# A change to a kernel

A Trainium2 kernel in Tile. Each change is traced through the code before it is run; then its result is given, and at the end why.

## The inputs

From the reference program:

~~~python
D_MODEL = 2048
BATCH = 1
SEQ = 1024
DEPTH = 1
ATTN_HEAD_DIM = 64
ATTN_WIDTH = D_MODEL // 2
ATTN_HEADS = ATTN_WIDTH // ATTN_HEAD_DIM
ATTN_KV_HEADS = ATTN_HEADS // 4
ATTN_GROUP = ATTN_HEADS // ATTN_KV_HEADS
ATTN_KV_COLS = ATTN_KV_HEADS * ATTN_HEAD_DIM
WINDOW = 128
BLOCK = 128
HALO = -(-WINDOW // BLOCK)
N_BUCKETS = 32
MAX_DISTANCE = 128
RET_WIDTH = D_MODEL - ATTN_WIDTH
RET_HEADS = 8
RET_VAL_DIM = RET_WIDTH // RET_HEADS
RET_KEY_DIM = RET_VAL_DIM // 2
RET_QK_COLS = RET_HEADS * RET_KEY_DIM
CHUNK = 128
ROPE_BASE = 10000.0
MIX_WIDTH = ATTN_WIDTH + RET_WIDTH
SPLIT_SIZES = (ATTN_WIDTH, ATTN_KV_COLS, ATTN_KV_COLS, ATTN_WIDTH,
               RET_QK_COLS, RET_QK_COLS, RET_WIDTH, RET_WIDTH)
IN_WIDTH = sum(SPLIT_SIZES)
EPS = 1e-6
kernel_name = 'hymba_swa_retention_block'
_drawn_inputs = setup_inputs
def setup_inputs(seed: int = 0) -> dict:
    key = jax.random.key(seed)
    ks = jax.random.split(key, 12)
    f32 = jnp.float32
    x = jax.random.normal(ks[0], (BATCH, SEQ, D_MODEL), f32)
    norm_w = 1.0 + 0.02 * jax.random.normal(ks[1], (DEPTH, D_MODEL), f32)
    w_in = jax.random.normal(ks[2], (DEPTH, D_MODEL, IN_WIDTH), f32) * D_MODEL ** -0.5
    attn_sink = 0.5 * jax.random.normal(ks[3], (DEPTH, ATTN_HEADS), f32)
    rel_bias = 0.1 * jax.random.normal(ks[4], (N_BUCKETS, ATTN_HEADS), f32)
    attn_out_norm_w = 1.0 + 0.02 * jax.random.normal(ks[5], (DEPTH, ATTN_WIDTH), f32)
    scales = jnp.log(2.0 ** (5.0 + jnp.arange(RET_HEADS, dtype=f32)) - 1.0)
    ret_decay_fwd = scales[None] + 0.05 * jax.random.normal(ks[6], (DEPTH, RET_HEADS), f32)
    ret_decay_bwd = scales[None] + 0.05 * jax.random.normal(ks[7], (DEPTH, RET_HEADS), f32)
    ret_gn_w = 1.0 + 0.02 * jax.random.normal(ks[8], (DEPTH, RET_WIDTH), f32)
    w_out = jax.random.normal(ks[9], (DEPTH, MIX_WIDTH, D_MODEL), f32) * MIX_WIDTH ** -0.5
    final_norm_w = 1.0 + 0.02 * jax.random.normal(ks[10], (D_MODEL,), f32)
    return {'x': x, 'norm_w': norm_w, 'w_in': w_in, 'attn_sink': attn_sink,
            'rel_bias': rel_bias, 'attn_out_norm_w': attn_out_norm_w,
            'ret_decay_fwd': ret_decay_fwd, 'ret_decay_bwd': ret_decay_bwd,
            'ret_gn_w': ret_gn_w, 'w_out': w_out, 'final_norm_w': final_norm_w}
def setup_inputs(seed=0):
    import zlib
    import numpy as np
    out = dict(_drawn_inputs(seed))
    spreads = {}
    factors = {'attn_sink': 8.0, 'attn_out_norm_w': 7.398, 'ret_gn_w': 8.0, 'final_norm_w': 2.863}
    for name, (base, spread) in spreads.items():
        noise = np.random.default_rng([zlib.crc32(name.encode()), seed]).standard_normal(out[name].shape)
        drawn = base * np.exp(spread * noise) if base else spread * noise
        out[name] = __import__('jax').numpy.asarray(drawn.astype(out[name].dtype))
    for name, factor in factors.items():
        out[name] = (out[name] * factor).astype(out[name].dtype)
    return out
~~~

## The kernel

This version passes the check below. Parts that the changes do not touch are left out, as marked.

~~~python
from collections import deque
from contextlib import ExitStack
import concourse.bass as bass
import concourse.tile as tile
from concourse import mybir
from concourse._compat import with_exitstack
from concourse.masks import make_identity
F32 = mybir.dt.float32
F32R = mybir.dt.float32r
AF = mybir.ActivationFunctionType
ALU = mybir.AluOpType
PSUM = bass.MemoryType.PSUM
DRAM = bass.MemoryType.DRAM
S, D, E = 1024, 2048, 5632
NK = D // 128
NT = S // 128
EPS = 1e-6
ATT, RET = 0, 1024
STD = [("ka", 0), ("va", 0), ("qa", 0), ("qa", 1), ("qa", 2), ("qa", 3)]
FAST = []
for _p in range(4):
    FAST += [("qk", _p), ("vr", _p)]
    FAST += [("ga", 2 * _p), ("ga", 2 * _p + 1)] if _p < 2 else []
FAST += [("gr", _p) for _p in range(4)]
NS, NF = len(STD), len(FAST)
W_STD = 8 * NS
@with_exitstack
def hybrid_block(ctx: ExitStack, tc: tile.TileContext, a: dict, out: bass.AP):
    nc = tc.nc
    V, A, G, T, SP = nc.vector, nc.scalar, nc.gpsimd, nc.tensor, nc.sync
    dram = ctx.enter_context(tc.tile_pool(name="dram", bufs=1, space=DRAM))
    gd = dram.tile([2048, S], F32, name="gd")
    md = dram.tile([2048, S], F32, name="md")
    mpd = dram.tile([8, 128, 2, S], F32, name="mpd")
    kd = dram.tile([256, S], F32, name="kd")
    vd = dram.tile([4, 128, 8, 64], F32, name="vd")
    br = dram.tile([16, 512], F32, name="br")
    bd = dram.tile([16, 128, 512], F32, name="bd")
    dd = dram.tile([8, 128, 128], F32, name="dd")
    qdd = dram.tile([4, 128, 2, 128], F32, name="qdd")
    rbd = dram.tile([128, S], F32, name="rbd")
    qsd = dram.tile([8, 2, 128, S], F32, name="qsd")
    cd = dram.tile([2, 28, 128, S], F32, name="cd")
    yd = dram.tile([NF, 4, 128, 512], F32, name="yd")
    rqk = dram.tile([4, 2, 128, S], F32, name="rqk")
    vrd = dram.tile([4, 128, 8, 256], F32, name="vrd")
    cp = ctx.enter_context(tc.tile_pool(name="const", bufs=1))
    hp = ctx.enter_context(tc.tile_pool(name="h", bufs=1))
    wp = ctx.enter_context(tc.tile_pool(name="w", bufs=1))
    com = ctx.enter_context(tc.tile_pool(name="com", bufs=1))
    ps = ctx.enter_context(tc.tile_pool(name="ps", bufs=1, space=PSUM))
    ph_ctx = ctx.enter_context(ExitStack())
    stp = ph_ctx.enter_context(tc.tile_pool(name="start", bufs=1))
    hT = hp.tile([128, 28, 1024], F32R, name="hT")
    ident = cp.tile([128, 128], F32, name="ident")
    nw = cp.tile([128, NK], F32, name="nw")
    ew = cp.tile([128, 16], F32, name="ew")
    nsink = cp.tile([128, 16], F32, name="nsink")
    sink = cp.tile([128, 16], F32, name="sink")
    kdec = cp.tile([128, 16], F32, name="kdec")
    cdec = cp.tile([128, 16], F32, name="cdec")
    rcol = cp.tile([128, 8], F32, name="rcol")
    mhalf = cp.tile([128, 8], F32, name="mhalf")
    ones = cp.tile([128, 2], F32, name="ones")
    cnt = [0]
    phase = [stp]
    def nm(p):
        cnt[0] += 1
        return f"{p}{cnt[0]}"
    pend, given, serial = deque(), {}, {}
    def out_of(pool, shape, dt, tag, bufs):
        n = given[tag] = given.get(tag, -1) + 1
        last = max((k for k, x in enumerate(pend) if x[2][0] == tag and x[2][1] <= n - bufs), default=-1)
        for _ in range(last + 1):
            pend.popleft()[1]()
        t = pool.tile(shape, dt, tag=tag, name=nm(tag + "_"), bufs=bufs)
        serial[t.name] = (tag, n)
        return t
    def store(dst, src, t, then=None, delay=5):
        def go():
            SP.dma_start(dst, src)
            if then is not None:
                then()
        pend.append((pt[0] + delay, go, serial[t.name]))
    def flush(everything=False):
        while pend and (everything or pend[0][0] <= pt[0]):
            pend.popleft()[1]()
    def t2(dt=F32):
        return out_of(com, [128, 512], dt, "t2", 6)
    def et_(tag):
        return out_of(com, [128, 512], F32, tag, 2 if tag == "e12" else 1)
    def rt(dt):
        return wp.tile([128, 512], dt, tag="r", name=nm("r"), bufs=8)
    def wpair(i):
        return tuple(wp.tile([128, 512], F32R, tag=t, name=nm(t), bufs=3) for t in ("wh", "wl"))
    def small(k, tag, bufs=1):
        return phase[0].tile([128, k], F32, tag=tag, name=nm(tag), bufs=bufs)
    def psum(tag, bufs):
        return ps.tile([128, 512], F32, tag=tag, name=nm("ps" + tag), bufs=bufs)
    def pS():
        return psum("S", 2)
    def pT():
        return psum("T", 1)
    def pO():
        return psum("O", 1)
    def pM():
        return [psum("Ma", 2), psum("Ma", 2), psum("Mb", 2), psum("Mb", 2)]
    def tt(eng, o, x, y, op):
        eng.tensor_tensor(o, x, y, op)
    def stt(eng, o, x, s, y, op0, op1):
        eng.scalar_tensor_tensor(o, x, s, y, op0, op1)
    def split(o_hi, o_lo, x, eng=None):
        A.copy(o_hi, x)
        tt(eng or V, o_lo, x, o_hi.bitcast(F32), ALU.subtract)
    def rsqrt_small(v, k, tag, bufs=1):
        y = small(k, tag + "y", bufs)
        t = small(k, tag + "t", bufs)
        tt(G, y, v, mhalf[:, :k], ALU.pow)
        tt(V, t, v, y, ALU.mult)
        tt(V, t, t, y, ALU.mult)
        V.tensor_scalar(t, t, -0.5, 1.5, ALU.mult, ALU.add)
        return y, t
    def col_to_rows(col, dst):
        for h in range(2):
            p = pS()
            for i in range(4):
                c = 4 * h + i
                T.matmul(
                    p[:, 128 * i : 128 * i + 128],
                    col[:, c : c + 1].to_broadcast([128, 128]),
                    ident,
                    start=(i == 0),
                    stop=True,
                    skip_group_check=True,
                )
            A.copy(dst[h], p)
    wraw, wsp = {}, {}
    n_w = [W_STD]
    def w_src(i):
        if i >= W_STD:
            return a["w_out"][(i - W_STD) % 64]
        u, j = divmod(i, 8)
        return a["w_in"][8 * u + (j + 7) % 8 if u == NS - 1 else i]
    def w_load(i):
        if i < n_w[0] and i not in wraw and i not in wsp:
            r = et_(("e11", "e21")[i % 2] if i < W_STD else ("e11", "e22", "e21", "e12")[i % 4])
            SP.dma_start(r, w_src(i))
            wraw[i] = r
    def w_split(i):
        if i < n_w[0] and i not in wsp:
            hi, lo = wpair(i)
            split(hi, lo, wraw.pop(i), G if i < W_STD else V)
            wsp[i] = (hi, lo)
# ... lines 154 to 173 left out
    def point():
        pt[0] += 1
        flush()
        if pt[0] >= due[0]:
            due[0] = max(due[0], pt[0] - 1) + pace[0]
            pump(jobs, 1)
        pump(post, 1)
        if pt[0] >= adue[0]:
            adue[0] = max(adue[0], pt[0] - 1) + apace[0]
            pump(aux, 1)
    def drain(queue, until):
        while until not in done:
            if not queue:
                flush(True)
                if until is None or until in done:
                    return
            g, _ = queue[0]
            try:
                queue[0] = (g, next(g))
            except StopIteration:
                queue.popleft()
    xraw, xrest = {}, {}
    def t4():
        return stp.tile([128, 1024], F32, tag="t4", name=nm("t4_"), bufs=5)
    def x_load(k):
        if k < NK:
            xraw[k] = t4()
            if k:
                SP.dma_start(xraw[k], a["xT"][k])
            else:
                for z in range(2):
                    SP.dma_start(xraw[k][:, 512 * z : 512 * z + 512], a["xT"][k][:, 512 * z : 512 * z + 512])
    def hx(k, part, c0, c1):
        if k < 14:
            return hT[:, 2 * k + part, c0:c1]
        z = c0 // 512
        return xrest[k, part, z][:, c0 - 512 * z : c1 - 512 * z]
# ... lines 211 to 227 left out
    def setup():
        make_identity(nc, ident)
        SP.dma_start(ew, a["ew"])
        sb = a["attn_sink"]
        SP.dma_start(sink, bass.AP(tensor=sb.tensor, offset=sb.offset, ap=[[0, 128], [1, 16]]))
        G.memset(mhalf, -0.5)
        V.tensor_scalar(ew, ew, 0.5, None, ALU.mult)
        V.tensor_scalar(nsink, sink, -1.0, None, ALU.mult)
        yield
# ... lines 237 to 249 left out
    def bias_copies(g):
        yield ready("rows")
        for h in range(4 * g, 4 * g + 4):
            r = t2()
            b0 = br[h : h + 1, 0:512]
            SP.dma_start(r, bass.AP(tensor=b0.tensor, offset=b0.offset, ap=[[0, 128], [1, 512]]))
            yield
            yield
            store(bd[h], r, r, (lambda: done.add(("bias", g))) if h % 4 == 3 else None, 1)
            yield
# ... lines 260 to 280 left out
        for _ in range(7):
# ... lines 282 to 345 left out
    def combine(ph):
        loaded = {}
        def load(j):
            loaded[j] = [t4() for _ in range(2)]
            for y in range(2):
                SP.dma_start(loaded[j][y], a["xT"][8 * ph + 4 * y + j])
# ... lines 352 to 355 left out
        for j in range(4):
            b = []
            for y in range(2):
                k = 8 * ph + 4 * y + j
                for z in range(2):
                    b.append(loaded[j][y][:, 512 * z : 512 * z + 512])
                    stt(V, b[-1], b[-1], nw[:, k : k + 1], rb[z], ALU.mult, ALU.mult)
            b11, b12, b21, b22 = b
            def row(p, t):
                c = out_of(stp, [128, 1024], F32R, "crow", 4)
                split(c[:, 0:512], c[:, 512:1024], t)
                last = (lambda: done.add(("built", ph))) if (j, p) == (3, 5) else None
                store(cd[ph, 4 * p + j], c.bitcast(F32), c, last)
            row(0, b11)
            yield
            tt(V, b11, b12, b11, ALU.subtract)
            row(3, b11)
            yield
            tt(V, b12, b22, b12, ALU.subtract)
            row(4, b12)
            yield
            tt(V, b11, b22, b11, ALU.subtract)
            row(2, b11)
            yield
            row(6, b22)
            yield
            row(1, b21)
            yield
            tt(V, b21, b21, b11, ALU.subtract)
            row(5, b21)
            if j + 2 < 4:
                load(j + 2)
            yield
    def k_post(tiles):
        while "rb" not in done:
            yield
        for b, t in enumerate(tiles):
            et, hf = b // 2, b % 2
            stt(V, t, t, 0.125, rb[hf], ALU.mult, ALU.mult)
            store(kd[128 * et : 128 * et + 128, 512 * hf : 512 * hf + 512], t, t)
            yield
    def q_post(i, tiles):
# ... lines 398 to 410 left out
    def attn_job(g):
        att = phase[0]
        def k4(dt):
            return att.tile([128, 1024], dt, tag="k4", name=nm("k4_"), bufs=3)
        kh, kl, vs = k4(F32R), k4(F32R), k4(F32R)
        bias, qj, P, PT, st = {}, {}, {}, {}, {}
        def load_bias(h):
            bias[h] = att.tile([128, 384], F32, tag="bias", name=nm("bias"), bufs=3)
            b0 = bd[4 * g + h : 4 * g + h + 1, 0:1, 127:128]
            SP.dma_start(bias[h], bass.AP(tensor=b0.tensor, offset=b0.offset, ap=[[511, 128], [1, 384]]))
        def q_load(b2):
            pr, n = divmod(2 * b2, 8)
            q = att.tile([128, 2, 256], F32R, tag="qj", name=nm("qj"), bufs=2)
            for part in range(2):
                src = qsd[2 * g + pr, part, :, 128 * n : 128 * n + 256]
                SP.dma_start(q[64 * part : 64 * part + 64].bitcast(F32), src.rearrange("(c d) t -> d c t", c=2))
            qj[b2] = q
# ... lines 428 to 431 left out
        for hf in range(2):
# ... lines 433 to 435 left out
            raws.append(kr)
        vr = t2()
        SP.dma_start(vr, vd[g].rearrange("p t d -> p (t d)"))
        yield
        for hf in range(2):
            split(kh[:, 512 * hf : 512 * hf + 512], kl[:, 512 * hf : 512 * hf + 512], raws[hf])
        vr3 = vr.rearrange("p (t d) -> p t d", d=64)
        vs3 = vs.rearrange("p (t d) -> p t d", d=128)
        A.copy(vs3[:, :, 0:64], vr3)
        tt(V, vs3[:, :, 64:128], vr3, vs3[:, :, 0:64].bitcast(F32), ALU.subtract)
        yield
        for t in range(32 + 8):
            if t < 32:
                b, c = divmod(t, 2)
                pr, n = divmod(b, 8)
                head = 4 * g + 2 * pr + c
                m0, m1 = max(n - 1, 0), min(n + 2, 8)
                W, k0 = 128 * (m1 - m0), 128 * (m0 - n + 1)
                q = qj[b // 2][:, c, 128 * (n % 2) : 128 * (n % 2) + 128]
# ... lines 455 to 460 left out
                x = att.tile([128, 388], F32, tag="P", name=nm("P"), bufs=5)
                V.tensor_copy(x[:, W : W + 1], nsink[:, head : head + 1])
                P[t] = x
                V.tensor_tensor_reduce(
                    x[:, :W], p[:, :W], bias[2 * pr + c][:, k0 : k0 + W], -1.0, nsink[:, head : head + 1],
                    ALU.add, ALU.min, nmx[:, c : c + 1],
                )
                A.activation(
                    x[:, : W + 1], x[:, : W + 1], AF.Exp, bias=nmx[:, c : c + 1], scale=-1.0, accum_out=sums[:, c : c + 1]
                )
                if c == 1:
                    V.reciprocal(sums, sums)
                    y = P[t - 1]
                    V.tensor_scalar(y[:, :W], y[:, :W], sums[:, 0:1], None, ALU.mult)
                    A.activation(x[:, :W], x[:, :W], AF.Copy, scale=sums[:, 1:2])
                if t in (4, 16):
                    load_bias(2 if t == 4 else 3)
                if t % 4 == 0 and t + 4 < 32:
                    q_load(t // 4 + 1)
            if t >= 6 and t % 2 == 0 and (t - 6) // 2 < 16:
                b = (t - 6) // 2
                pr, n = divmod(b, 8)
                m0, m1 = max(n - 1, 0), min(n + 2, 8)
                hi, lo = PT.pop(b)
                o = pO()
                for i in range(m1 - m0):
                    T.matmul(o[:, :256], vs3[:, m0 + i, :], hi[:, i, :, :], start=(i == 0), stop=False)
                    T.matmul(o[:, :256], vs3[:, m0 + i, :], lo[:, i, :, :], start=False, stop=(i == m1 - m0 - 1))
                u = out_of(att, [128, 2, 128], F32, "u", 3)
                A.copy(u.rearrange("p h q -> p (h q)"), o[:, :256])
                last = (lambda: done.add(("attn", g))) if b == 15 else None
                store(mpd[2 * g + pr, :, :, 128 * n : 128 * n + 128], u, u, last)
            if t >= 4 and t - 4 < 32:
# ... lines 494 to 501 left out
                if c == 0:
                    PT[b] = tuple(
                        att.tile([128, 3, 2, 128], F32R, tag=w, name=nm(w), bufs=1) for w in ("PTh", "PTl")
# ... lines 505 to 510 left out
    def attn_sum(g):
        for kk in (2 * g, 2 * g + 1):
            for hf in range(2):
                sl = slice(512 * hf, 512 * hf + 512)
                x, y = t2(), t2()
                for part, z in ((0, x), (1, y)):
                    SP.dma_start(z, mpd[kk, 64 * part : 64 * part + 64, :, sl].rearrange("d h t -> (d h) t"))
                yield
                yield
                tt(V, x, x, y, ALU.add)
                last = (lambda: done.add(("sum", g))) if kk % 2 and hf else None
                store(md[128 * kk : 128 * kk + 128, sl], x, x, last)
                if kk:
                    A.activation(y, x, AF.Square)
                    tt(G, acc[0][:, sl], acc[0][:, sl], y, ALU.add)
                else:
                    A.activation(acc[0][:, sl], x, AF.Square)
                yield
    def attn_norm():
# ... lines 530 to 539 left out
        for _ in range(5):
            yield
        rA = phase[0].tile([128, 1024], F32, tag="k4", name="rA", bufs=3)
# ... lines 543 to 546 left out
    def ret_job(p):
        rp = phase[0]
        def r4(tag):
            return rp.tile([128, 1024], F32, tag=tag, name=nm(tag), bufs=1)
        rq, rk = r4("rq"), r4("rk")
        vt = rp.tile([128, 8, 256], F32, tag="vt", name=nm("vt"))
# ... lines 553 to 555 left out
        dt = rp.tile([128, 2, 128], F32, tag="dt", name=nm("dt"))
        SP.dma_start(dt, dd[2 * p : 2 * p + 2].rearrange("h j i -> j h i"))
        qd = rp.tile([128, 2, 128], F32, tag="qd", name=nm("qd"))
# ... lines 559 to 561 left out
        kT, SD, ST, QS, O = {}, {}, {}, {}, {}
        kcol = kdec.rearrange("p (d h) -> p h d", d=2)[:, 2 * p : 2 * p + 2, :]
        def k_tr(h):
            q = pT()
            for c in range(4):
                T.transpose(q[:, 128 * c : 128 * c + 128], rk[:, 512 * h + 128 * c : 512 * h + 128 * c + 128], ident)
            kT[h] = r4(f"kT{h}")
            dst = kT[h].rearrange("p (c a d x) -> p c a d x", c=4, a=2, d=2)
            src = q.rearrange("p (c a x) -> p c a x", c=4, a=2)
            for ah in range(2):
                for d in range(2):
                    A.activation(dst[:, :, ah, d, :], src[:, :, ah, :], AF.Copy, scale=kcol[:, ah, d : d + 1])
        def s_t(ah, h):
            q = pS()
            for c in range(4):
                sl = slice(512 * h + 128 * c, 512 * h + 128 * c + 128)
                T.matmul(
                    q[:, 128 * c : 128 * c + 128], rk[64 * ah : 64 * ah + 64, sl], rq[64 * ah : 64 * ah + 64, sl],
                    start=(c == 0), stop=True, skip_group_check=True,
                )
            sd = rp.tile([128, 4, 128], F32, tag="sd", name=nm("sd"), bufs=2)
            tt(V, sd, q.rearrange("p (c i) -> p c i", c=4), dt[:, ah : ah + 1, :].to_broadcast([128, 4, 128]), ALU.mult)
            SD[ah, h] = sd
        def vsl(c8, ah):
            return vt[:, c8, 128 * ah : 128 * ah + 128]
        def kv(ah, h):
            q = pS()
            k4 = kT[h].rearrange("p (c a x) -> p c a x", c=4, a=2)
            for c in range(4):
                T.matmul(
                    q[:, 128 * c : 128 * c + 128], k4[:, c, ah, :], vsl(4 * h + c, ah),
                    start=(c == 0), stop=True, skip_group_check=True,
                )
            if h == 0:
                ST[ah] = r4("ST")
                G.memset(ST[ah][0:64, 0:128], 0.0)
                G.memset(ST[ah][64:128, 896:1024], 0.0)
            s = ST[ah]
            if h == 0:
                V.tensor_copy(s[64:128, 0:384], q[64:128, 128:512])
            else:
                V.tensor_copy(s[64:128, 384:896], q[64:128, :])
            gf = cdec[0:64, 2 * p + ah : 2 * p + ah + 1]
            for c in range(4):
                n = 4 * h + c
                if n < 7:
                    stt(V, s[0:64, 128 * n + 128 : 128 * n + 256], s[0:64, 128 * n : 128 * n + 128], gf,
                        q[0:64, 128 * c : 128 * c + 128], ALU.mult, ALU.add)
            if h == 1:
                gb = cdec[64:128, 8 + 2 * p + ah : 9 + 2 * p + ah]
                for n in range(5, -1, -1):
                    stt(V, s[64:128, 128 * n : 128 * n + 128], s[64:128, 128 * n + 128 : 128 * n + 256], gb,
                        s[64:128, 128 * n : 128 * n + 128], ALU.mult, ALU.add)
        def q_dec(ah):
            x = r4("qs")
            src = rq[64 * ah : 64 * ah + 64, :].rearrange("p (c i) -> p c i", c=8)
            for d in range(2):
                tt(G if d else V, x[64 * d : 64 * d + 64, :].rearrange("p (c i) -> p c i", c=8), src,
                   qd[64 * ah : 64 * ah + 64, d : d + 1, :].to_broadcast([64, 8, 128]), ALU.mult)
            QS[ah] = x
        def o_mm(ah, h, part):
            if part == 0:
                O[ah, h] = pO()
            o = O[ah, h]
            for c in (0, 1) if part == 0 else (2, 3):
                n = 4 * h + c
                T.matmul(o[:, 128 * c : 128 * c + 128], SD[ah, h][:, c, :], vsl(n, ah),
                         start=(c == 0), stop=False, skip_group_check=True)
                T.matmul(o[:, 128 * c : 128 * c + 128], QS[ah][:, 128 * n : 128 * n + 128],
                         ST[ah][:, 128 * n : 128 * n + 128], start=False, stop=True, skip_group_check=True)
            if part == 1:
                stats = small(24, "bst", 2)
                mv = small(8, "bmv", 2)
                on = rp.tile([128, 4, 128], F32, tag="on", name=nm("on"), bufs=2)
                A.copy(on.rearrange("p c d -> p (c d)"), o)
                for c in range(4):
                    V.bn_stats(stats[:, 6 * c : 6 * c + 6], on[:, c, :])
                    V.bn_aggr(mv[:, 2 * c : 2 * c + 2], stats[:, 6 * c : 6 * c + 6])
                mv2 = mv.rearrange("p (c z) -> p c z", z=2)
                v = small(4, "bnv", 2)
                V.tensor_scalar(v, mv2[:, :, 1], EPS, None, ALU.add)
                y, t = rsqrt_small(v, 4, "bn", 2)
                tt(V, y, y, t, ALU.mult)
                stt(V, t, mv2[:, :, 0], -1.0, y, ALU.mult, ALU.mult)
                for c in range(4):
                    A.activation(on[:, c, :], on[:, c, :], AF.Identity, bias=t[:, c : c + 1], scale=y[:, c : c + 1])
                O[ah, h] = on
        def o_tr(ah, h):
            on = O.pop((ah, h))
            q = pT()
            for c in range(4):
                T.transpose(q[:, 128 * c : 128 * c + 128], on[:, c, :], ident)
            e0 = RET + 128 * (2 * p + ah)
            so = t2()
            A.copy(so, q)
            last = (lambda: done.add(("ret", p))) if (ah, h) == (1, 1) else None
            store(md[e0 : e0 + 128, 512 * h : 512 * h + 512], so, so, last)
        k_tr(0)
        s_t(0, 0)
        yield
        k_tr(1)
        q_dec(0)
        yield
        kv(0, 0)
        yield
        kv(0, 1)
        yield
        s_t(0, 1)
        yield
        o_mm(0, 0, 0)
        yield
        o_mm(0, 0, 1)
        yield
        s_t(1, 0)
        yield
        o_mm(0, 1, 0)
        yield
        o_tr(0, 0)
        o_mm(0, 1, 1)
        yield
        kv(1, 0)
        q_dec(1)
        yield
        kv(1, 1)
        yield
        o_tr(0, 1)
        s_t(1, 1)
        yield
        o_mm(1, 0, 0)
        yield
        o_mm(1, 0, 1)
        yield
        o_mm(1, 1, 0)
        yield
        yield
        o_tr(1, 0)
        o_mm(1, 1, 1)
        for _ in range(4):
            yield
        o_tr(1, 1)
        yield
    omix = {}
    def orow(r, part):
        return hT[:, r, 512 * part : 512 * part + 512] if r < 28 else omix[r][part]
    mixing = deque()
    def premix(kk):
        for hf in range(2):
            sl = slice(512 * hf, 512 * hf + 512)
            r, g, n = t2(), t2(), t2()
            SP.dma_start(r, md[128 * kk : 128 * kk + 128, sl])
            SP.dma_start(g, gd[128 * kk : 128 * kk + 128, sl])
            SP.dma_start(n, rbd[:, sl])
            yield
            yield
            tt(G, g, g, n, ALU.mult)
            yield
            stt(V, r, r, ew[:, kk : kk + 1], g, ALU.mult, ALU.mult)
            store(md[128 * kk : 128 * kk + 128, sl], r, r, (lambda: done.add(("pre", kk))) if hf else None)
    def mixed_load(kk, hf):
        r, g = t2(), None
        sl = slice(512 * hf, 512 * hf + 512)
        SP.dma_start(r, md[128 * kk : 128 * kk + 128, sl])
        if kk >= 8:
            g = t2()
            SP.dma_start(g, gd[128 * kk : 128 * kk + 128, sl])
        mixing.append((kk, hf, r, g))
    def mixed_row():
        kk, hf, r, g = mixing.popleft()
        if g is not None:
            stt(V, r, r, ew[:, kk : kk + 1], g, ALU.mult, ALU.mult)
        row = 16 * hf + kk
        if row >= 28:
            omix[row] = (rt(F32R), rt(F32R))
        split(orow(row, 0), orow(row, 1), r)
    def evac(u, b, p, st):
        kind, i = STD[u]
        hf = b % 2
        d = t2()
        if kind == "va":
# ... lines 741 to 747 left out
            for z in range(2):
                store(
                    vd[:, :, 2 * b + z, :].rearrange("g p d -> p g d"),
                    d[:, 256 * z : 256 * z + 256].rearrange("p (g d) -> p g d", g=4), d,
                )
        elif kind == "ka":
            (V.tensor_copy if b % 2 else A.copy)(d, p)
        else:
            tt(V, d, p, rb[hf], ALU.mult)
        st.append(d)
    def c_load(ph, r):
        SP.dma_start(hT[:, r, :].bitcast(F32), cd[ph, r])
    SP.dma_start(nw, a["nw"])
    w_load(0)
    x_load(0)
# ... lines 763 to 779 left out
    def ready(*names):
        return lambda: all(n in done for n in names)
    def attention(g):
        yield ready(("qa", g), ("bias", g), "att")
        yield from attn_job(g)
    def after(gen, *names):
        yield ready(*names)
        yield from gen
# ... lines 788 to 790 left out
    for u, (kind, i) in enumerate(STD):
# ... lines 792 to 794 left out
        st = []
        last_u = u == NS - 1
        for pos in range(NK):
# ... lines 798 to 806 left out
            if last_u and pos == 0:
# ... lines 808 to 810 left out
                phase[0] = ph_ctx.enter_context(tc.tile_pool(name="att", bufs=1, reuse_waits="tile"))
                acc[0] = phase[0].tile([128, 1024], F32, tag="acc", name="acc")
                done.add("att")
                for g in range(1, 4):
                    aux.append((bias_copies(g), None))
                for g in range(4):
                    aux.append((after(attn_sum(g), ("attn", g)), None))
                apace[0] = 4.0
            if last_u and pos >= 3:
                for r in range(2 * pos - 6, 2 * pos - 4):
                    c_load(0, r)
            wh, wl = wsp[wi]
            first, last = pos == 0, pos == NK - 1
            for b in range(4):
                p = banks[b]
                if kind == "va":
                    for z in range(2):
                        s0 = 128 * (2 * b + z)
# ... lines 829 to 852 left out
    raws, sums, ready_w, banks, outs = {}, {}, {}, {}, {}
    def raw_load(q, names):
        if q < 2 * NF:
            for x in names:
                raws[q, x] = rt(F32)
                SP.dma_start(raws[q, x], a["w_fast"][q, int(str(x)[-1])])
# ... lines 859 to 864 left out
    def prep(q, p):
        def w(x):
            return raws[q, x]
        if p == 0:
            src = raws.pop((q, "early 0"), None) or w(0)
        elif p == 1:
            src = raws.pop((q, "early 1"), None) or w(1)
        elif p == 2:
            s1, s2 = rt(F32), rt(F32)
            sums[q] = (s1, s2)
            tt(G, s1, w(2), w(3), ALU.add)
            tt(G, s2, s1, w(0), ALU.subtract)
            src = s2
        elif p == 3:
            src = sums[q][0]
        elif p == 4:
            tt(G, w(2), w(0), w(2), ALU.subtract)
            src = w(2)
        elif p == 5:
            src = w(3)
        else:
            src = sums[q][1]
        hi, lo = wpair(q)
        split(hi, lo, src, G)
        ready_w[q, p] = (hi, lo)
        if p == 3:
            tt(G, sums[q][1], w(1), sums[q][1], ALU.subtract)
        for at, names in loads.get((q, p), ()):
            raw_load(at, names)
    def multiply(q, p):
        if p in (0, 1, 3):
            banks[q, "abc"[(0, 1, 3).index(p)]] = psum("Ma" if p == 0 else "Mb", 2)
        bank = banks[q, {0: "a", 2: "a", 4: "a", 5: "a", 1: "b", 3: "c", 6: "c"}[p]]
        wh, wl = ready_w.pop((q, p))
        for j in range(4):
            ws = slice(128 * j, 128 * j + 128)
            hh, hl = hT[:, 4 * p + j, 0:512], hT[:, 4 * p + j, 512:1024]
            T.matmul(bank, wh[:, ws], hh, start=(j == 0 and p in (0, 1, 3)), stop=False, skip_group_check=True)
            T.matmul(bank, wh[:, ws], hl, start=False, stop=False, skip_group_check=True)
            T.matmul(bank, wl[:, ws], hh, start=False, stop=(j == 3), skip_group_check=True)
            point()
    later = deque()
    def partial(q, b):
        if (q, b) not in outs:
            outs[q, b] = et_(("e11", "e12", "e21", "e22")[b])
            if q >= NF:
                SP.dma_start(outs[q, b], yd[q - NF, b])
        return outs[q, b]
    def collect(q, p):
        x, ph = q % NF, q // NF
        ba, bb, bc = (banks.get((q, c)) for c in "abc")
        def take(b, bank):
            o = partial(q, b)
            if ph:
                tt(V, o, bank, o, ALU.add)
            else:
                A.copy(o, bank)
            return o
        if p == 0:
            take(0, ba)
        elif p == 1:
            tt(V, outs[q, 0], bb, outs[q, 0], ALU.add)
            deliver(q, 0)
        elif p == 2:
            take(1, ba)
        elif p == 4:
            take(3, ba)
            tt(V, outs[q, 3], bc, outs[q, 3], ALU.add)
            deliver(q, 3)
        elif p == 5:
            take(2, ba)
            deliver(q, 2)
        elif p == 6:
            tt(V, outs[q, 1], bc, outs[q, 1], ALU.add)
            deliver(q, 1)
    count = {}
    def deliver(q, b):
        t = outs.pop((q, b))
        if q < NF:
            store(yd[q, b], t, t)
            return
        kind, i = FAST[q - NF]
        et, hf = b // 2, b % 2
        sl = slice(512 * hf, 512 * hf + 512)
        def finished():
            count[kind, i] = count.get((kind, i), 0) + 1
            if count[kind, i] == 4:
                done.add((kind, i))
        if kind in ("ga", "gr"):
            e = t2()
            A.activation(e, t, AF.Tanh, scale=0.5)
            stt(V, t, e, 1.0, t, ALU.add, ALU.mult)
            c = (0 if kind == "ga" else 8) + 2 * i + et
            store(gd[128 * c : 128 * c + 128, sl], t, t, finished)
        elif kind == "qk":
            cs, sn = t2(), t2()
            SP.dma_start(cs, a["cos"][:, sl])
            SP.dma_start(sn, a["sin"][:, sl])
            def rope():
                sh = t2()
                V.stream_shuffle(sh, t, [i ^ 1 for i in range(32)])
                tt(G, t, t, cs, ALU.mult)
                tt(V, sh, sh, sn, ALU.mult)
                tt(V, t, t, sh, ALU.add)
                store(rqk[i, et, :, sl], t, t, finished)
            later.append(rope)
        else:
            def to_tokens():
                p = pT()
                for c in range(4):
                    T.transpose(p[:, 128 * c : 128 * c + 128], t[:, 128 * c : 128 * c + 128], ident)
                o = t2()
                A.copy(o, p)
                dst = vrd[i, :, 4 * hf : 4 * hf + 4, 128 * et : 128 * et + 128]
                store(dst, o.rearrange("p (c e) -> p c e", c=4), o, finished)
            later.append(to_tokens)
    slots = []
    for q in range(2 * NF):
# ... lines 983 to 993 left out
        else:
            slots += [(q, 2), (q, 3), (q, 4)]
    slots += [(2 * NF - 1, 5), (2 * NF - 1, 6)]
    LAST = 2 * NF - 1
    def retention(p):
        yield ready(("qk", p), ("vr", p), "ret")
        yield from ret_job(p)
    raw_load(0, (0, 1, 2, 3))
    prep(*slots[0])
    for r in range(26, 28):
        c_load(0, r)
    prep(*slots[1])
    step[0] = 16 * NS
    old = deque()
    for n, (q, p) in enumerate(slots):
        if n + 2 < len(slots):
            prep(*slots[n + 2])
        if n + 1 < len(slots):
            q1, p1 = slots[n + 1]
            if q1 >= NF and p1 in (0, 2, 4, 5):
                partial(q1, {0: 0, 2: 1, 4: 3, 5: 2}[p1])
        multiply(q, p)
        now, ready_fns = later, list(later)
        later.clear()
        collect(q, p)
        for f in ready_fns:
            f()
        if old:
            pp = old.popleft()
            for j in range(4):
                c_load(1, 4 * pp + j)
        if q == NF - 1:
            old.append(p)
        if (q, p) == (NF + 2, 2):
            drain(jobs, ("attn", 3))
            drain(aux, ("sum", 3))
# ... lines 1030 to 1032 left out
            phase[0] = ph_ctx.enter_context(tc.tile_pool(name="ret", bufs=1, reuse_waits="tile"))
# ... lines 1034 to 1051 left out
            w_load(W_STD)
            w_load(W_STD + 1)
            w_split(W_STD)
    while mixing:
        mixed_row()
    base = 16 * NS
    outp = None
    half1 = deque(range(16))
    for hf in range(2):
        ys = []
        for cb in range(4):
# ... lines 1063 to 1066 left out
            for k in range(NK):
# ... lines 1068 to 1080 left out
                if un == 0 and k == 14:
                    ph_ctx.close()
                    outp = phase[0] = ph_ctx.enter_context(tc.tile_pool(name="outp", bufs=1, reuse_waits="tile"))
                    fw = outp.tile([128, D], F32, name="fw")
# ... lines 1085 to 1127 left out
def evac_out(nc, a, outp, ys, hf, cb, b, p, nm, t2):
    if cb == 0:
        y = outp.tile([128, D], F32, tag="y", name=nm("y"), bufs=4)
        q = outp.tile([128, 4], F32, tag="yq", name=nm("yq"), bufs=8)
        ys.append((y, q))
    y, q = ys[b]
    r = t2()
    tok = 512 * hf + 128 * b
    sl = slice(512 * cb, 512 * cb + 512)
    nc.sync.dma_start(r, a["x"][tok : tok + 128, sl])
    nc.vector.tensor_tensor(y[:, sl], p, r, ALU.add)
    nc.scalar.activation(r, y[:, sl], AF.Square, accum_out=q[:, cb : cb + 1])
def finish_out(nc, ys, which, fw, out, hf, rsqrt_small, small):
    V = nc.vector
# ... lines 1142 to 1154 left out
def finish_last(nc, a, outp, yq, p, fw, out, rsqrt_small, small, nm, t2):
    V, A = nc.vector, nc.scalar
# ... lines 1157 to 1164 left out
        sl = slice(512 * cb, 512 * cb + 512)
# ... lines 1166 to 1168 left out
        sl, c = slice(1536 + 256 * z, 1792 + 256 * z), slice(256 * z, 256 * z + 256)
        V.tensor_tensor(y[:, sl], p[:, c], r[:, c], ALU.add)
        nc.scalar.activation(r[:, c], y[:, sl], AF.Square, accum_out=h[:, z : z + 1])
    sl = slice(1536, 2048)
# ... lines 1173 to 1178 left out
        sl = slice(512 * cb, 512 * cb + 512)
# ... lines 1180 to 1214 left out
def _layout(i):
# ... lines 1216 to 1219 left out
    qa, ka, va, ga, qr, kr, vr, gr = 0, 1024, 1280, 1536, 2560, 3072, 3584, 4608
    def columns(kind, n):
        if kind == "qk":
            return np.concatenate([w[:, qr + 128 * n : qr + 128 * n + 128], w[:, kr + 128 * n : kr + 128 * n + 128]], axis=1)
        c0 = {"qa": qa, "ka": ka, "va": va, "ga": ga, "vr": vr, "gr": gr}[kind] + 256 * n
        c = w[:, c0 : c0 + 256]
        return c[:, paired(256)] if kind == "ga" else c
    def paired(n):
        return np.arange(n).reshape(-1, 2, 64).transpose(0, 2, 1).reshape(-1)
# ... lines 1229 to 1253 left out
def kernel(**inputs):
# ... lines 1255 to 1258 left out
    arrays, args = {}, {}
    for name, v in _layout(inputs).items():
        v = np.ascontiguousarray(v)
        arrays["in_" + name] = v
        args[name] = nc.dram_tensor("in_" + name, v.shape, mybir.dt.from_np(v.dtype), kind="ExternalInput").ap()
    out = nc.dram_tensor("out_0", (S, D), F32, kind="ExternalOutput").ap()
# ... lines 1265 to 1269 left out
~~~

## The check

Each version is built for the chip and then run in the instruction-level simulator with its race detector on. The run must end, and the outputs must be finite and agree with the reference within bounds. A version can fail by a data race, a semaphore race, a deadlock, NaN or inf, wrong values, a read of memory that it has not written, or a refusal by the build. The simulator fills memory that was never written with NaN and refuses most reads of bytes that still belong to an earlier tile. Tile gives a tile its slot at its first write; tiles of one tag take their slots in the order in which the code first writes them, while other ready work may be reordered; a deadlock over slots is found when the kernel is built.

## Change 1, to the kernel above

~~~diff
--- before.py
+++ after.py
@@ -40,7 +40,7 @@
     qdd = dram.tile([4, 128, 2, 128], F32, name="qdd")
     rbd = dram.tile([128, S], F32, name="rbd")
     qsd = dram.tile([8, 2, 128, S], F32, name="qsd")
-    cd = dram.tile([2, 28, 128, S], F32, name="cd")
+    cd = dram.tile([2, 28, 128, 512], F32, name="cd")
     yd = dram.tile([NF, 4, 128, 512], F32, name="yd")
     rqk = dram.tile([4, 2, 128, S], F32, name="rqk")
     vrd = dram.tile([4, 128, 8, 256], F32, name="vrd")
@@ -82,6 +82,10 @@
             if then is not None:
                 then()
         pend.append((pt[0] + delay, go, serial[t.name]))
+    def held(t, bufs):
+        tag, n = serial[t.name]
+        assert given[tag] - n < bufs, (tag, n, given[tag])
+        return t
     def flush(everything=False):
         while pend and (everything or pend[0][0] <= pt[0]):
             pend.popleft()[1]()
@@ -98,9 +102,9 @@
     def psum(tag, bufs):
         return ps.tile([128, 512], F32, tag=tag, name=nm("ps" + tag), bufs=bufs)
     def pS():
-        return psum("S", 2)
+        return psum("ST", 3)
     def pT():
-        return psum("T", 1)
+        return psum("ST", 3)
     def pO():
         return psum("O", 1)
     def pM():
@@ -116,10 +120,12 @@
         y = small(k, tag + "y", bufs)
         t = small(k, tag + "t", bufs)
         tt(G, y, v, mhalf[:, :k], ALU.pow)
+        newton(t, v, y)
+        return y, t
+    def newton(t, v, y):
         tt(V, t, v, y, ALU.mult)
         tt(V, t, t, y, ALU.mult)
         V.tensor_scalar(t, t, -0.5, 1.5, ALU.mult, ALU.add)
-        return y, t
     def col_to_rows(col, dst):
         for h in range(2):
             p = pS()
@@ -194,7 +200,7 @@
                 queue.popleft()
     xraw, xrest = {}, {}
     def t4():
-        return stp.tile([128, 1024], F32, tag="t4", name=nm("t4_"), bufs=5)
+        return out_of(stp, [128, 1024], F32, "t4", 5)
     def x_load(k):
         if k < NK:
             xraw[k] = t4()
@@ -360,29 +366,23 @@
                 for z in range(2):
                     b.append(loaded[j][y][:, 512 * z : 512 * z + 512])
                     stt(V, b[-1], b[-1], nw[:, k : k + 1], rb[z], ALU.mult, ALU.mult)
+                yield
             b11, b12, b21, b22 = b
-            def row(p, t):
-                c = out_of(stp, [128, 1024], F32R, "crow", 4)
-                split(c[:, 0:512], c[:, 512:1024], t)
+            for p, x, y in ((0, b11, 0), (6, b22, 1), (1, b21, 1)):
+                store(cd[ph, 4 * p + j], x, loaded[j][y])
+            def less(p, x, y):
+                c = out_of(stp, [128, 512], F32, "crow", 8)
+                tt(V, c, x, y, ALU.subtract)
                 last = (lambda: done.add(("built", ph))) if (j, p) == (3, 5) else None
-                store(cd[ph, 4 * p + j], c.bitcast(F32), c, last)
-            row(0, b11)
-            yield
-            tt(V, b11, b12, b11, ALU.subtract)
-            row(3, b11)
-            yield
-            tt(V, b12, b22, b12, ALU.subtract)
-            row(4, b12)
-            yield
-            tt(V, b11, b22, b11, ALU.subtract)
-            row(2, b11)
-            yield
-            row(6, b22)
-            yield
-            row(1, b21)
-            yield
-            tt(V, b21, b21, b11, ALU.subtract)
-            row(5, b21)
+                store(cd[ph, 4 * p + j], c, c, last)
+                return c
+            c1 = less(3, b12, b11)
+            yield
+            c2 = less(2, b22, c1)
+            yield
+            less(4, b22, b12)
+            yield
+            less(5, b21, c2)
             if j + 2 < 4:
                 load(j + 2)
             yield
@@ -444,6 +444,15 @@
         A.copy(vs3[:, :, 0:64], vr3)
         tt(V, vs3[:, :, 64:128], vr3, vs3[:, :, 0:64].bitcast(F32), ALU.subtract)
         yield
+        def normalise(b):
+            n = b % 8
+            W = 128 * (min(n + 2, 8) - max(n - 1, 0))
+            sums = st.pop(b)[1]
+            V.reciprocal(sums, sums)
+            x, y = P[2 * b], P[2 * b + 1]
+            V.tensor_scalar(x[:, :W], x[:, :W], sums[:, 0:1], None, ALU.mult)
+            A.activation(y[:, :W], y[:, :W], AF.Copy, scale=sums[:, 1:2])
+        yield
         for t in range(32 + 8):
             if t < 32:
                 b, c = divmod(t, 2)
@@ -468,15 +477,14 @@
                 A.activation(
                     x[:, : W + 1], x[:, : W + 1], AF.Exp, bias=nmx[:, c : c + 1], scale=-1.0, accum_out=sums[:, c : c + 1]
                 )
-                if c == 1:
-                    V.reciprocal(sums, sums)
-                    y = P[t - 1]
-                    V.tensor_scalar(y[:, :W], y[:, :W], sums[:, 0:1], None, ALU.mult)
-                    A.activation(x[:, :W], x[:, :W], AF.Copy, scale=sums[:, 1:2])
+                if c == 0 and b:
+                    normalise(b - 1)
                 if t in (4, 16):
                     load_bias(2 if t == 4 else 3)
                 if t % 4 == 0 and t + 4 < 32:
                     q_load(t // 4 + 1)
+            if t == 32:
+                normalise(15)
             if t >= 6 and t % 2 == 0 and (t - 6) // 2 < 16:
                 b = (t - 6) // 2
                 pr, n = divmod(b, 8)
@@ -640,12 +648,18 @@
                 mv2 = mv.rearrange("p (c z) -> p c z", z=2)
                 v = small(4, "bnv", 2)
                 V.tensor_scalar(v, mv2[:, :, 1], EPS, None, ALU.add)
-                y, t = rsqrt_small(v, 4, "bn", 2)
-                tt(V, y, y, t, ALU.mult)
-                stt(V, t, mv2[:, :, 0], -1.0, y, ALU.mult, ALU.mult)
-                for c in range(4):
-                    A.activation(on[:, c, :], on[:, c, :], AF.Identity, bias=t[:, c : c + 1], scale=y[:, c : c + 1])
-                O[ah, h] = on
+                y = small(4, "bny", 2)
+                tt(G, y, v, mhalf[:, :4], ALU.pow)
+                O[ah, h] = (on, mv2, v, y)
+        def o_fin(ah, h):
+            on, mv2, v, y = O[ah, h]
+            t = small(4, "bnt", 2)
+            newton(t, v, y)
+            tt(V, y, y, t, ALU.mult)
+            stt(V, t, mv2[:, :, 0], -1.0, y, ALU.mult, ALU.mult)
+            for c in range(4):
+                A.activation(on[:, c, :], on[:, c, :], AF.Identity, bias=t[:, c : c + 1], scale=y[:, c : c + 1])
+            O[ah, h] = on
         def o_tr(ah, h):
             on = O.pop((ah, h))
             q = pT()
@@ -656,50 +670,37 @@
             A.copy(so, q)
             last = (lambda: done.add(("ret", p))) if (ah, h) == (1, 1) else None
             store(md[e0 : e0 + 128, 512 * h : 512 * h + 512], so, so, last)
-        k_tr(0)
-        s_t(0, 0)
-        yield
-        k_tr(1)
-        q_dec(0)
-        yield
-        kv(0, 0)
-        yield
-        kv(0, 1)
-        yield
-        s_t(0, 1)
-        yield
-        o_mm(0, 0, 0)
-        yield
-        o_mm(0, 0, 1)
-        yield
-        s_t(1, 0)
-        yield
-        o_mm(0, 1, 0)
-        yield
-        o_tr(0, 0)
-        o_mm(0, 1, 1)
-        yield
-        kv(1, 0)
-        q_dec(1)
-        yield
-        kv(1, 1)
-        yield
-        o_tr(0, 1)
-        s_t(1, 1)
-        yield
-        o_mm(1, 0, 0)
-        yield
-        o_mm(1, 0, 1)
-        yield
-        o_mm(1, 1, 0)
-        yield
-        yield
-        o_tr(1, 0)
-        o_mm(1, 1, 1)
-        for _ in range(4):
-            yield
-        o_tr(1, 1)
-        yield
+        for todo in (
+            ((k_tr, 0), (q_dec, 0)),
+            ((s_t, 0, 0),),
+            ((k_tr, 1),),
+            ((kv, 0, 0),),
+            ((s_t, 0, 1),),
+            ((kv, 0, 1),),
+            (),
+            (),
+            ((o_mm, 0, 0, 0),),
+            ((o_mm, 0, 0, 1),),
+            ((s_t, 1, 0),),
+            ((o_fin, 0, 0), (o_mm, 0, 1, 0)),
+            ((o_mm, 0, 1, 1),),
+            ((o_tr, 0, 0), (kv, 1, 0), (q_dec, 1)),
+            ((kv, 1, 1),),
+            ((o_fin, 0, 1),),
+            ((s_t, 1, 1),),
+            ((o_tr, 0, 1),),
+            ((o_mm, 1, 0, 0),),
+            ((o_mm, 1, 0, 1),),
+            ((o_mm, 1, 1, 0),),
+            ((o_fin, 1, 0), (o_mm, 1, 1, 1)),
+            (),
+            ((o_tr, 1, 0), (o_fin, 1, 1)),
+            (),
+            ((o_tr, 1, 1),),
+        ):
+            for f, *args in todo:
+                f(*args)
+            yield
     omix = {}
     def orow(r, part):
         return hT[:, r, 512 * part : 512 * part + 512] if r < 28 else omix[r][part]
@@ -714,6 +715,7 @@
             yield
             yield
             tt(G, g, g, n, ALU.mult)
+            yield
             yield
             stt(V, r, r, ew[:, kk : kk + 1], g, ALU.mult, ALU.mult)
             store(md[128 * kk : 128 * kk + 128, sl], r, r, (lambda: done.add(("pre", kk))) if hf else None)
@@ -755,8 +757,12 @@
         else:
             tt(V, d, p, rb[hf], ALU.mult)
         st.append(d)
+    staged = {}
     def c_load(ph, r):
-        SP.dma_start(hT[:, r, :].bitcast(F32), cd[ph, r])
+        staged[r] = out_of(com, [128, 512], F32, "t2", 6)
+        SP.dma_start(staged[r], cd[ph, r])
+    def c_split(r):
+        split(hT[:, r, 0:512], hT[:, r, 512:1024], held(staged.pop(r), 6))
     SP.dma_start(nw, a["nw"])
     w_load(0)
     x_load(0)
@@ -816,8 +822,11 @@
                 for g in range(4):
                     aux.append((after(attn_sum(g), ("attn", g)), None))
                 apace[0] = 4.0
-            if last_u and pos >= 3:
+            if last_u and pos >= 2:
                 for r in range(2 * pos - 6, 2 * pos - 4):
+                    if r >= 0:
+                        c_split(r)
+                for r in range(2 * pos - 4, 2 * pos - 2):
                     c_load(0, r)
             wh, wl = wsp[wi]
             first, last = pos == 0, pos == NK - 1
@@ -953,20 +962,27 @@
         if kind in ("ga", "gr"):
             e = t2()
             A.activation(e, t, AF.Tanh, scale=0.5)
-            stt(V, t, e, 1.0, t, ALU.add, ALU.mult)
-            c = (0 if kind == "ga" else 8) + 2 * i + et
-            store(gd[128 * c : 128 * c + 128, sl], t, t, finished)
+            def gate():
+                stt(V, t, held(e, 6), 1.0, t, ALU.add, ALU.mult)
+                c = (0 if kind == "ga" else 8) + 2 * i + et
+                store(gd[128 * c : 128 * c + 128, sl], t, t, finished)
+            later.append(gate)
         elif kind == "qk":
             cs, sn = t2(), t2()
             SP.dma_start(cs, a["cos"][:, sl])
             SP.dma_start(sn, a["sin"][:, sl])
             def rope():
                 sh = t2()
-                V.stream_shuffle(sh, t, [i ^ 1 for i in range(32)])
+                V.stream_shuffle(sh, t, [z ^ 1 for z in range(32)])
                 tt(G, t, t, cs, ALU.mult)
                 tt(V, sh, sh, sn, ALU.mult)
-                tt(V, t, t, sh, ALU.add)
-                store(rqk[i, et, :, sl], t, t, finished)
+                def add():
+                    tt(V, t, t, held(sh, 6), ALU.add)
+                    store(rqk[i, et, :, sl], t, t, finished)
+                if q == NF:
+                    add()
+                else:
+                    later.append(add)
             later.append(rope)
         else:
             def to_tokens():
@@ -1001,10 +1017,10 @@
     raw_load(0, (0, 1, 2, 3))
     prep(*slots[0])
     for r in range(26, 28):
-        c_load(0, r)
+        c_split(r)
     prep(*slots[1])
     step[0] = 16 * NS
-    old = deque()
+    old, coming = deque(), deque()
     for n, (q, p) in enumerate(slots):
         if n + 2 < len(slots):
             prep(*slots[n + 2])
@@ -1018,12 +1034,15 @@
         collect(q, p)
         for f in ready_fns:
             f()
-        if old:
-            pp = old.popleft()
-            for j in range(4):
-                c_load(1, 4 * pp + j)
+        for _ in range(2):
+            if old and old[0][0] <= n:
+                c_split(old.popleft()[1])
+            if coming:
+                r = coming.popleft()
+                c_load(1, r)
+                old.append((n + 1, r))
         if q == NF - 1:
-            old.append(p)
+            coming.extend(4 * p + j for j in range(4))
         if (q, p) == (NF + 2, 2):
             drain(jobs, ("attn", 3))
             drain(aux, ("sum", 3))
@@ -1052,6 +1071,8 @@
             w_load(W_STD)
             w_load(W_STD + 1)
             w_split(W_STD)
+    while later:
+        later.popleft()()
     while mixing:
         mixed_row()
     base = 16 * NS
~~~

### Trace

1. The diff in order.
 - `cd` becomes `[2, 28, 128, 512]`.
 - `held` is a Python assert on the serial number of a tile.
 - `pS` (2 banks) and `pT` (1 bank) share tag `ST` with 3 banks.
 - `newton` is cut out of `rsqrt_small`.
 - `t4` goes through `out_of`.
 - `combine` stores raw 512-column rows, with `crow` now 8 x 512.
 - `attn_job` gains `normalise`, one block later.
 - `ret_job` splits `o_fin` from `o_mm` and takes a new order.
 - `premix` gains a yield.
 - `c_load` stages into `t2`, and `c_split` writes `hT`.
 - `gate` and `add` are deferred through `later`.
 - The phase-1 row queue becomes `coming` and `old`.
 - `later` is emptied after the slots.

2. `combine` arithmetic. `b` is filled y-major: b11=(y0,z0), b12=(y0,z1), b21=(y1,z0), b22=(y1,z1). The old code wrote row 3 = b12-b11, row 4 = b22-b12, row 2 = b22-(b12-b11), row 5 = b21-row2, and rows 0, 6, 1 raw. The new code has c1=`less(3, b12, b11)`, c2=`less(2, b22, c1)`, `less(4, b22, b12)` and `less(5, b21, c2)`. The triples `(0, b11, 0), (6, b22, 1), (1, b21, 1)` name the owning tile correctly. All seven rows agree.

3. `combine` lifetimes. Does a raw store read a `t4` slot after it is reused? The store registers `serial[t.name]`, which exists only because `t4` now uses `out_of`. If the tiles of j=0 are n and n+1, j=1 has n+2 and n+3, and `load(2)` takes n+4 and n+5. Tile n+5 first pops every pending store with serial <= n. `crow` makes four tiles per j out of 8, and c2 is read two tiles later. `crow` occupies 8 x 2048 bytes, as 4 x 4096 did. `pend` is FIFO, so the store that marks `built` follows all the others. Closed.

4. `hT` contents. DMA used to bring hi and lo already split. Now `A.copy` writes columns 0:512 in F32R, and `tt` writes 512:1024 as staged minus hi. `multiply` reads exactly `0:512` as hh and `512:1024` as hl. The producers are compute engines and the staging read is SBUF.

5. Phase-0 rows. At pos 2 the splits are r=-2,-1 (skipped) and the loads are 0,1. At pos 3, rows 0,1 are split and 2,3 loaded. At pos 15, rows 24,25 are split and 26,27 loaded, and those two are split after the first `prep`. Row r is still overwritten at pos r//2+3, when `hx` for k=r//2 has been read. No row is lost.

6. Can `held(..., 6)` fire? For the first row of a pair, n, the partner is n+1, so four further `t2` tiles are allowed. After pos 15, four `evac` calls take exactly four if they fall in that gap, giving 5 < 6. One bias copy or other `t2` in between would make 6 and stop the build. `pump`, the evac placement and the job timing are partly left out, so the count cannot be completed. The `if q == NF: add()` exception looks like an accommodation of this same assert, but proves nothing here. Open, with moderate risk.

7. PSUM. The tags are ST 3, O 1, Ma 2 and Mb 2, which is 8 banks as before. Each printed `pS`/`pT` tile is written at once and read by A or V soon after; for example `k_tr` is followed by four activations and `o_tr` by one copy. No printed user holds one across a later `pS`/`pT` allocation that its own read needs. Some users are left out, the call inside `sumsq` among them.

8. `normalise`. At t=2b it handles b-1, so P[2b-2] and P[2b-1] are scaled at t=2b. They are transposed at t=2b+2 and 2b+3, judging by `t >= 4`. For b=1 that is t=2, with transposes at 4 and 5. For b=15, `if t == 32` scales P[30] and P[31], before t=34 and 35. P has 5 slots and t-4..t are live: five. W is recomputed from n=b%8 and equals the loop's W. `st[b]` is allocated before block b-1's `sums` is read; the allocation of `sums` is in the left-out lines and cannot be read.

9. `ret_job`, entries numbered from 0.
 - `kv(0,0)` at 3 follows `k_tr(0)` at 0; `kv(0,1)` at 5 follows `k_tr(1)` at 2.
 - `sd` has 2 slots: `s_t(1,0)` at 10 follows the last read of SD(0,0) at 9, and `s_t(1,1)` at 16 follows that of SD(0,1) at 12.
 - ST and `qs` are single: `kv(1,0)` and `q_dec(1)` at 13 follow `o_mm(0,1,1)` at 12.
 - The single O bank is copied out at 9, 12, 19 and 21, before each next `pO`.
 - `on` has 2 slots: (0,0) leaves at 13, (0,1) at 17, and (1,0) begins at 19.
 - Every `o_fin` (11, 15, 21, 23) precedes its `o_tr` (13, 17, 23, 25). At 23, `o_tr(1,0)` uses the pair finished at 21.
 - `bmv`, `bnv` and `bny` stay within two live sets.
 
 `newton` returns t, and y*t and -mean*y follow as before. Values are unchanged.

10. `gate`, `rope` and `add`. The tiles `t` have tags e11..e22. b=0 is delivered at p=1 and its tag is next wanted for the following q's p=0, several slots later; e12 has two buffers. So a gate run one slot late still precedes the next claim. `finished` moves with the store, so `ready` waits see it later but never early. `while later` emits the last gate before `mixed_row`. Whether a left-out line issues `mixed_load` on a gr row before that gate cannot be seen.

11. Phase-1 rows. Two rows load per slot and each is split in the next. If (NF-1,0) is at slot 0 and (NF-1,1) within the next two slots, with p=2,3,4 at 4,5,6, then p0 loads at 1,2, p1 at 3,4, p2 at 5,6, p3 at 7,8 and p4 at 9,10, with splits ending at 11. (NF,4) multiplies at 13. p5 ends its splits at 13 and is used at 14 or later; p6 ends at 15. In a plain p order or a later start, the splits could end in the slot that multiplies. The interleaving lines of `slots` are left out, though the trailing `(2 * NF - 1, 5), (2 * NF - 1, 6)` and the "early 0/1" loads suggest that p=0,1 are interleaved with the previous q's 5,6. Open, with some risk of stale rows.

12. `premix` holds r and g one yield longer. The final `stt` depends on no newer `t2`, so a newer tile merely waits for its release and no cycle forms.

13. Weighing. No fault is certain from the printed lines. The open places are the `held` count (build refusal), the pace of phase-1 rows (wrong values) and the buffers of `sums` (deadlock). The riskiest new access is the late `c_split` into `hT` ahead of `multiply`; the line bounding it is `if old and old[0][0] <= n`, at two rows a slot. The arithmetic, tags and lifetimes that can be read all hold, so the forecast is a pass.

Verdict before the run: it passes the check (chance of passing: 69 in 100).

### Result

The version passed the check.

## Why change 1 passed

A near version produced NaN or inf:

~~~text
NonfiniteError: gd_57 has 65536 nan elements, 100%
~~~

From that version to this one:

~~~diff
--- before.py
+++ after.py
@@ -83,4 +83,8 @@
                 then()
         pend.append((pt[0] + delay, go, serial[t.name]))
+    def held(t, bufs):
+        tag, n = serial[t.name]
+        assert given[tag] - n < bufs, (tag, n, given[tag])
+        return t
     def flush(everything=False):
         while pend and (everything or pend[0][0] <= pt[0]):
@@ -756,8 +760,8 @@
     staged = {}
     def c_load(ph, r):
-        staged[r] = t2()
+        staged[r] = out_of(com, [128, 512], F32, "t2", 6)
         SP.dma_start(staged[r], cd[ph, r])
     def c_split(r):
-        split(hT[:, r, 0:512], hT[:, r, 512:1024], staged.pop(r))
+        split(hT[:, r, 0:512], hT[:, r, 512:1024], held(staged.pop(r), 6))
     SP.dma_start(nw, a["nw"])
     w_load(0)
@@ -960,5 +964,5 @@
             A.activation(e, t, AF.Tanh, scale=0.5)
             def gate():
-                stt(V, t, e, 1.0, t, ALU.add, ALU.mult)
+                stt(V, t, held(e, 6), 1.0, t, ALU.add, ALU.mult)
                 c = (0 if kind == "ga" else 8) + 2 * i + et
                 store(gd[128 * c : 128 * c + 128, sl], t, t, finished)
@@ -974,7 +978,10 @@
                 tt(V, sh, sh, sn, ALU.mult)
                 def add():
-                    tt(V, t, t, sh, ALU.add)
+                    tt(V, t, t, held(sh, 6), ALU.add)
                     store(rqk[i, et, :, sl], t, t, finished)
-                later.append(add)
+                if q == NF:
+                    add()
+                else:
+                    later.append(add)
             later.append(rope)
         else:
@@ -1065,4 +1072,6 @@
             w_load(W_STD + 1)
             w_split(W_STD)
+    while later:
+        later.popleft()()
     while mixing:
         mixed_row()
~~~

The easiest place to break was the deferral itself. Inside the slot loop, `ready_fns` is copied and `later` is cleared before `collect(q, p)`, so a `gate` appended by `deliver` in one slot runs in the next. The last slot, `(2 * NF - 1, 6)`, has no next slot. There `collect` calls `deliver(q, 1)` on the final FAST entry, `("gr", 3)`. With b=1, et=0 and hf=1, so c = 8 + 6 + 0 = 14, and the store inside that gate is `gd[1792:1920, 512:1024]`: 128 x 512 = 65536 elements. The gate of `(LAST, 5)` was already run in the last slot, so exactly one gate is left.

The near version lacked `while later: later.popleft()()`. Its message, `gd_57 has 65536 nan elements, 100%`, matches one whole block never stored, in memory the simulator fills with NaN. The reader is likely the `gd` load in `mixed_load` for kk=14, hf=1; its call site is left out. The `held` lines only assert and alter no data, and `if q == NF: add()` only moves a store to `rqk`, not to `gd`. Before the change, `deliver` multiplied a gate and queued its store at once, so no gate could be left behind. The rule comes from the code: a queue run one turn late needs a final emptying before its results are used, if the last turn appends to it.

The trace in hindsight. Step 10 decided it: "`while later` emits the last gate before `mixed_row`". It did not count the single leftover gate, and step 13 named `c_split` as the riskiest access instead.

Step 9 is false in "`newton` returns t": `newton` has no return statement and writes t in place. The values are still unchanged.

The pass settles, for this build and simulator run, the doubts of steps 6, 8 and 11: no `held` assert fired, the `sums` buffers caused no deadlock, and the phase-1 rows gave right values. Those steps, and the read order in step 10, rested on left-out lines. Step 10 also left out that `add` normally runs two slots late. The chip itself: not run.

To carry over. When work is moved into a queue that each loop turn runs one turn late, count what the last turn appends and find the line that runs it before its result is read.
